# A change to a kernel

A Trainium2 kernel in Tile for eight cores. Each change is traced through the code before it is run; then its result is given, and at the end why.

## The inputs

From the reference program:

~~~python
D_MODEL = 1024
BATCH = 1
SEQ = 1024
DEPTH = 1
GRID_W = 64
CTX_LEN = 256
N_MOD = 6
EPS = 1e-6
NEG_INF = -1e30
HEAD_DIM = 64
NA_WIDTH = D_MODEL // 2
NA_HEADS = NA_WIDTH // HEAD_DIM
LRU_WIDTH = D_MODEL // 4
LRU_HEADS = 4
LRU_BLOCK = LRU_WIDTH // LRU_HEADS
SC_WIDTH = D_MODEL - NA_WIDTH - LRU_WIDTH
COL_Q = 0
COL_K = COL_Q + NA_WIDTH
COL_V = COL_K + NA_WIDTH
COL_RX = COL_V + NA_WIDTH
COL_RG = COL_RX + LRU_WIDTH
COL_SB = COL_RG + LRU_WIDTH
COL_SC = COL_SB + SC_WIDTH
COL_SX = COL_SC + SC_WIDTH
IN_WIDTH = COL_SX + SC_WIDTH
LRU_CONV = 4
LRU_CONV_LEFT = 2
RG_C = 8.0
SC_CONV = 3
SC_CONV_LEFT = 1
WIN_R = 8
WIN_C = 16
Q_COLS = 16
K_COLS = 32
N_EXPERTS = 16
N_GROUPS = 4
E_PER_GROUP = N_EXPERTS // N_GROUPS
TOP_K = 2
D_EXPERT = 512
kernel_name = 'hybrid_na_rglru_shortconv_moe_dit'
~~~

The reference program's inputs, by name, type and shape, before any split over the cores:

~~~text
x: bfloat16 [1, 1024, 1024]
c: bfloat16 [1, 1024]
ctx: bfloat16 [1, 256, 1024]
c_ctx: bfloat16 [1024]
w_ada: bfloat16 [1, 1024, 6144]
b_ada: bfloat16 [1, 6144]
norm_mix_g: bfloat16 [1, 1024]
w_in: bfloat16 [1, 1024, 2816]
lru_conv_w: bfloat16 [1, 4, 256]
lru_conv_b: bfloat16 [1, 256]
rg_w: bfloat16 [1, 2, 2, 4, 64, 64]
rg_b: bfloat16 [1, 2, 2, 256]
rg_lam: bfloat16 [1, 2, 256]
na_rpb: bfloat16 [1, 8, 15, 31]
sc_conv_w: bfloat16 [1, 3, 256]
sc_conv_b: bfloat16 [1, 256]
mix_out_g: bfloat16 [1, 1024]
w_out: bfloat16 [1, 1024, 1024]
norm_ffn_g: bfloat16 [1, 1024]
w_router: bfloat16 [1024, 16]
b_router: bfloat16 [16]
w_gate: bfloat16 [1, 16, 1024, 512]
w_up: bfloat16 [1, 16, 1024, 512]
w_down: bfloat16 [1, 16, 512, 1024]
final_g: bfloat16 [1024]
~~~

## The kernel

This version passes the check below. Parts that the changes do not touch are left out, as marked.

~~~python
import numpy as np
import ml_dtypes
import concourse.bass as bass
from concourse import mybir
A = mybir.AluOpType
F = mybir.ActivationFunctionType
X = mybir.AxisListType.X
bf = mybir.dt.bfloat16
f32 = mybir.dt.float32
ALL = ("core_a", "core_b", "hbm")
G8 = [list(range(8))]
CAP = 48
# ... lines 13 to 34 left out
KC0 = [0, 8, 24, 32]
COLCLS = [0, 1, 1, 2]
def _consts():
    b16 = lambda a: np.ascontiguousarray(a).astype(ml_dtypes.bfloat16)
    ident = np.eye(128)
# ... lines 40 to 49 left out
    pack = b16(np.concatenate([ident, upper, grp, iota, addi], axis=1))
    sel = np.zeros((8, 128, 64))
# ... lines 52 to 56 left out
    for rh in range(2):
        for cb in (0, 1, 3):
            m = np.full((8, 16, 12, 32), NEG)
            for r_ in range(8):
                row = rh * 8 + 7 - r_
                r0 = min(max(row - 4, 0), 8)
                for c_ in range(16):
                    col = cb * 16 + 15 - c_
                    c0 = min(max(col - 8, 0), 48)
                    for j in range(12):
                        kr = rh * 4 + j
                        if r0 <= kr < r0 + 8:
                            lo = c0 - KC0[cb]
# ... lines 70 to 72 left out
def kernel(tc, ins, outs):
    nc = tc.nc
    V, S, P, T, Y = nc.vector, nc.scalar, nc.gpsimd, nc.tensor, nc.sync
    pid = nc.sync.partition_id()
    pack_np, sel_np, masks_np = _consts()
    pack_d = nc.inline_tensor(pack_np, name="k_pack")
    sel_d = nc.inline_tensor(sel_np, name="k_sel")
    masks_d = nc.inline_tensor(masks_np, name="k_masks")
# ... lines 81 to 84 left out
    with tc.sbuf_pool(name="per", bufs=1) as per, tc.psum_pool(name="ps", bufs=2) as ps:
        def mm():
            return ps.tile([128, 512], f32, tag="mm", name="mm")
        def big():
            return ps.tile([128, 1024], f32, tag="s", name="s")
        def tt():
            return ps.tile([128, 1024], bf, tag="t", name="t")
        def tf():
            return ps.tile([128, 512], f32, tag="t", name="tf")
        x_sb = per.tile([128, 1024], bf, name="x_sb")
# ... lines 95 to 101 stand in the diff
        g5b = per.tile([128, 1024], bf, name="g5b")
        vT = per.tile([128, 64], f32, name="vT")
        mhalf = per.tile([128, 1], f32, name="mhalf")
        wrA = per.tile([128, 8, 16], f32, name="wrA")
        cb16 = per.tile([128, 16], f32, name="cb16")
        yr = per.tile([128, 8, 128], f32, name="yr")
        ident = pack[:, 0:128]
        upper = pack[:, 128:256]
# ... lines 110 to 112 left out
        V.memset(mhalf[:], -0.5)
        identf = per.tile([128, 128], f32, name="identf")
        with tc.sbuf_pool(name="ea", bufs=1) as ea:
            with tc.sbuf_pool(name="e0", bufs=1) as e0:
                ctx_sb = e0.tile([32, 1024], bf, name="ctx_sb")
                vr = e0.tile([64, 128], bf, name="vr")
                vr2 = e0.tile([16, 128], bf, name="vr2")
                wi_raw = e0.tile([128, 2816], bf, name="wi_raw")
# ... lines 121 to 130 stand in the diff
                S.dma_start(out=vr[24:32, :], in_=ins["norm_mix_g"][0].rearrange("(a b) -> a b", b=128))
                S.dma_start(out=vr[32:40, :], in_=ins["norm_ffn_g"][0].rearrange("(a b) -> a b", b=128))
                og = ins["mix_out_g"][0]
# ... lines 134 to 167 stand in the diff
                S.activation(junk[0:32, :], ctx_sb[:], F.Square, accum_out=ms[0:32, 1:2])
                for (n, i) in ((128, 0), (32, 1)):
                    V.tensor_scalar(out=rs[0:n, i : i + 1], in0=ms[0:n, i : i + 1], scalar1=1 / 1024, scalar2=1e-6, op0=A.mult, op1=A.add)
                    P.tensor_tensor(out=rs[0:n, i : i + 1], in0=rs[0:n, i : i + 1], in1=mhalf[0:n, :], op=A.pow)
                pt = tt()
                pc = tt()
# ... lines 174 to 220 stand in the diff
                S.activation(th[:], vT[:, 0:16], F.Tanh, scale=0.5)
                V.tensor_scalar(out=th[:], in0=th[:], scalar1=1.0, scalar2=0.5, op0=A.add, op1=A.mult)
                V.tensor_tensor(out=condf[:], in0=th[:], in1=vT[:, 0:16], op=A.mult)
                V.tensor_copy(cond[:, 0, :], condf[:])
                V.tensor_tensor(out=cond[:, 1, :], in0=condf[:], in1=cond[:, 0, :], op=A.subtract)
                condv = cond[:].rearrange("p a (w k) -> p k a w", w=2)
                pm = mm()
                for m in range(6):
# ... lines 229 to 263 stand in the diff
                bu2 = ea.tile([128, 5], f32, name="bu2")
                for (n, c0, c1) in ((0, 0, 4), (64, 4, 5)):
                    V.tensor_copy(bu2[n:128, c0:c1], pb[n:128, 0:10].rearrange("p (i a) -> p a i", a=2)[:, 0, c0:c1])
                    V.tensor_tensor(out=bu[n:128, c0:c1], in0=bu2[n:128, c0:c1], in1=pb[n:128, 0:10].rearrange("p (i a) -> p a i", a=2)[:, 1, c0:c1], op=A.add)
                m48b = ea.tile([128, 24], bf, name="m48b")
                V.tensor_copy(m48b[:], m48[:, 0, 24:48])
                gfb = e0.tile([128, 1024], bf, name="gfb")
                Y.dma_start(out=gfb[:], in_=ins["norm_ffn_g"][0].partition_broadcast(128))
                for ci, (dst, lo) in enumerate(((g2b, 16), (shb2, 24), (afb, 32), (g5b, 40))):
                    pr = big()
                    for k in range(8):
                        if ci == 0:
                            T.matmul(pr[:, k * 128 : k * 128 + 128], lhsT=m48[:, 0, lo + k : lo + k + 1].to_broadcast([128, 128]), rhs=identf[:], start=True, stop=True)
                        else:
                            T.matmul(pr[:, k * 128 : k * 128 + 128], lhsT=m48b[:, lo - 24 + k : lo - 23 + k].to_broadcast([128, 128]), rhs=ident, start=True, stop=True)
                    for h in range(2):
                        o_ = slice(h * 512, h * 512 + 512)
                        if ci == 2:
                            V.scalar_tensor_tensor(out=afb[:, o_], in0=pr[:, o_], scalar=1.0, in1=gfb[:, o_], op0=A.add, op1=A.mult)
# ... lines 283 to 291 stand in the diff
                sb_ = e1.tile([32, 1024], f32, name="sb_")
                CX = e1.tile([32, 1026], f32, name="CX")
                ysend = e1.tile([128, 1024], f32, name="ysend")
                for t_, a, b in ((RXs, 0, 2), (RXs, 1026, 1027), (RXc, 0, 2), (RXc, 258, 259), (CX, 0, 1), (CX, 1025, 1026)):
                    P.memset(t_[:, a:b], 0.0)
                def proj(out, w, c0, c1, rhs):
                    for z in range(2):
                        for k in range(8):
                            T.matmul(out, lhsT=w[:, z, k, c0:c1], rhs=rhs(k), start=z == 0 and k == 0, stop=z == 1 and k == 7)
# ... lines 301 to 315 stand in the diff
                for i in (1, 0, 2):
                    for h in range(2):
                        t0 = h * 512
                        pu = mm()
                        proj(pu[:], wl, i * 128, i * 128 + 128, lambda k: xk(k)[:, h * 4 : h * 4 + 4, 0:128])
                        ut = wk.tile([128, 512], f32, name="ut")
                        V.tensor_tensor(
                            out=ut[:].rearrange("p (r t) -> p r t", t=128),
                            in0=pu[:].rearrange("p (r t) -> p r t", t=128),
                            in1=rsr[:, h * 4 : h * 4 + 4, 0:128],
# ... lines 326 to 368 stand in the diff
                rgw = e1.tile([128, 2, 2, 32], bf, name="rgw")
                for z in range(2):
                    for g in range(2):
                        Y.dma_start(out=rgw[z * 64 : z * 64 + 64, g], in_=ins["rg_w"][0].rearrange("d g h c e -> g (h c) d e")[g])
                hb = e1.tile([64, 2], f32, name="hb")
                V.tensor_scalar(out=hb[:], in0=v2[0:64, 5:7], scalar1=0.5, scalar2=None, op0=A.mult)
                sp = e1.tile([64, 4], f32, name="sp")
                lam = v2[0:64, 7:8]
# ... lines 377 to 417 left out
                hh = ti
                V.tensor_tensor_scan(hh[:], aa[:], bb[:], 0.0, A.mult, A.add)
                hr = bb[0:32, 0:1024]
                S.copy(hr, hh[32:64, 256:1280][:, ::-1])
                P.tensor_tensor(out=hr, in0=hr, in1=hh[0:32, 256:1280], op=A.add)
                V.tensor_tensor(out=ysend[64:96, :], in0=hr, in1=gel[:], op=A.mult)
                sc = e1.tile([32, 1024], f32, name="sc")
                V.tensor_scalar(out=sc[:], in0=CX[:, 0:1024], scalar1=v2[0:32, 8:9], scalar2=v2[0:32, 11:12], op0=A.mult, op1=A.add)
# ... lines 426 to 478 stand in the diff
            P.tensor_copy(wrf[:], wrb[:])
            af = ea.tile([128, 8], f32, name="af")
            V.scalar_tensor_tensor(out=af[:], in0=m48[:, 0, 32:40], scalar=1.0, in1=vT[:, 32:40], op0=A.add, op1=A.mult)
            P.tensor_tensor(out=wrA[:], in0=wrf[:], in1=af[:].unsqueeze(2).to_broadcast([128, 8, 16]), op=A.mult)
            brt = ea.tile([1, 16], bf, name="brt")
            Y.dma_start(out=brt[:], in_=ins["b_router"][:].unsqueeze(0))
            pcr = mm()
            for k in range(8):
                T.matmul(pcr[0:1, 0:16], lhsT=m48[:, 0, 24 + k : 25 + k], rhs=wrf[:, k, :], start=k == 0, stop=k == 7)
            crow = ea.tile([1, 16], f32, name="crow")
            V.tensor_tensor(out=crow[:], in0=pcr[0:1, 0:16], in1=brt[:], op=A.add)
            onesf = ea.tile([1, 128], f32, name="onesf")
            V.memset(onesf[:], 1.0)
            pcr2 = mm()
            T.matmul(pcr2[:, 0:16], lhsT=onesf[:], rhs=crow[:], start=True, stop=True)
# ... lines 494 to 505 stand in the diff
            V.tensor_tensor(out=y2[:], in0=yr[:], in1=yr[:], op=A.mult)
            pg = mm()
            for r in range(8):
                T.matmul(pg[:, 0:128], lhsT=grpf[:], rhs=y2[:, r, :], start=r == 0, stop=r == 7)
            rg = la.tile([128, 128], f32, name="rg")
            V.tensor_scalar(out=rg[:], in0=pg[:, 0:128], scalar1=1e-6, scalar2=None, op0=A.add)
            P.tensor_tensor(out=rg[:], in0=rg[:], in1=mhalf[:].to_broadcast([128, 128]), op=A.pow)
            yh = la.tile([128, 2, 8, 128], bf, name="yh")
# ... lines 514 to 522 left out
            x1 = la.tile([128, 1024], f32, name="x1")
            for h in range(2):
                o_ = slice(h * 512, h * 512 + 512)
# ... lines 526 to 577 left out
            xg = []
            for hf in range(2):
                xd = la.tile([128, 8, 4, 2 * CAP], bf, name=f"xd{hf}")
                for d4 in range(4):
# ... lines 582 to 585 left out
                    for h in range(2):
                        src = pd[:, h * 512 : h * 512 + 8 * CAP].rearrange("p (s f) -> p s f", s=4)
# ... lines 588 to 593 left out
                with tc.collective(replica_groups=G8, shared_outs=[xg_[:]], sems=1) as cc:
                    (recv,) = cc.sems
                    inc = cc.remote_dma_broadcast_einops(xg_[:], xd[:].rearrange("p s d f -> p s (d f)"), remote_sem=recv, rearrange="R p S f -> S p R f")
                    cc.wait_inc(recv, inc, acquire=[xg_[:]])
# ... lines 598 to 600 left out
            for j in range(2):
# ... lines 602 to 606 left out
                )
                for t in range(NSL):
                    i = j * NSL + t
                    T.transpose(pw[:, i * 128 : i * 128 + 128], Dw[:, j, t].rearrange("p r s -> p (r s)"), ident)
            Wt = la.tile([128, 2 * NSL, 128], bf, name="Wt")
            V.tensor_copy(Wt[:].rearrange("p a b -> p (a b)"), pw[:, 0 : 2 * NSL * 128])
            yg = []
            for j in range(2):
# ... lines 615 to 624 stand in the diff
                        out=hid[:, m].rearrange("p t r s -> p r t s"),
                        in0=sg[:].rearrange("p (r t s) -> p r t s", r=8, s=16),
                        in1=pgu[:, 512 : 512 + 8 * CAP].rearrange("p (r t s) -> p r t s", r=8, s=16),
                        op=A.mult,
                    )
                ye = la.tile([128, NSL, 1024], bf, name=f"ye{j}")
                for t in range(NSL):
                    for h in range(2):
# ... lines 633 to 640 left out
                with tc.collective(replica_groups=G8, shared_outs=[yg_[:]], sems=1) as cc:
                    (recv,) = cc.sems
                    inc = cc.remote_dma_broadcast_einops(
                        yg_[:].rearrange("p t d -> p (t d)"), ye[:].rearrange("p t d -> p (t d)"), remote_sem=recv, rearrange="R (S a) f -> S (R a) f"
                    )
                    cc.wait_inc(recv, inc, acquire=[yg_[:]])
                yg.append(yg_)
            pf = big()
            for h in range(2):
                for i in range(2 * NSL):
# ... lines 651 to 657 stand in the diff
            ob = la.tile([128, 1024], bf, name="ob")
            V.scalar_tensor_tensor(out=ob[:], in0=x2[:], scalar=st[:, 6:7], in1=fgb[:], op0=A.mult, op1=A.mult)
            oe = la.tile([128, 8, 1024], bf, name="oe")
            with tc.collective(replica_groups=G8, shared_outs=[oe[:]], sems=1) as cc:
                (recv,) = cc.sems
                inc = cc.remote_dma_broadcast_einops(oe[:], ob[:], remote_sem=recv, repeat="R p f -> S p R f")
                cc.wait_inc(recv, inc, acquire=[oe[:]])
            Y.dma_start(out=outs[0][0].rearrange("(r p) d -> p r d", p=128), in_=oe[:])
~~~

## The check

Each version is built for the chip and then run in the instruction-level simulator with its race detector on. The run must end, and the outputs must be finite and agree with the reference within bounds. A version can fail by a data race, a semaphore race, a deadlock, NaN or inf, wrong values, a read of memory that it has not written, or a refusal by the build. The simulator fills memory that was never written with NaN and refuses most reads of bytes that still belong to an earlier tile. Tile gives a tile its slot at its first write; tiles of one tag take their slots in the order in which the code first writes them, while other ready work may be reordered; a deadlock over slots is found when the kernel is built.

## Change 1, to the kernel above

~~~diff
--- before.py
+++ after.py
@@ -95,7 +95,7 @@
         pack = per.tile([128, pack_np.shape[1]], bf, name="pack")
         wo = per.tile([128, 8, 1024], bf, name="wo")
         wg = per.tile([128, 2, 8, 512], bf, name="wg")
-        wu = per.tile([128, 2, 8, 512], bf, name="wu")
+        wu0 = per.tile([128, 8, 512], bf, name="wu0")
         g2b = per.tile([128, 1024], f32, name="g2b")
         shb2 = per.tile([128, 1024], bf, name="shb2")
         afb = per.tile([128, 1024], bf, name="afb")
@@ -121,10 +121,17 @@
                 wa = e0.tile([128, 8, 768], bf, name="wa")
                 sel = ea.tile([128, 64], bf, name="sel")
                 P.memset(vr[:], 0.0)
+                rs = ea.tile([128, 2], f32, name="rs")
+                V.memset(rs[:], 0.0)
                 P.memset(vr2[:], 0.0)
+                Y.dma_start(out=pack[:, 0:128], in_=pack_d[:, 0:128])
                 Y.dma_start(out=x_sb[:], in_=ins["x"][0])
                 Y.dma_start(out=ctx_sb[:], in_=ins["ctx"][0])
-                Y.dma_start(out=pack[:], in_=pack_d[:])
+                wav = ins["w_ada"][0].rearrange("(k p) n -> p k n", p=128)
+                Y.dma_start(out=wa[:, 0:4], in_=wav[:, 0:4])
+                Y.dma_start(out=wa[:, 4:8], in_=wav[:, 4:8])
+                Y.dma_start(out=wi_raw[:], in_=ins["w_in"][0])
+                Y.dma_start(out=pack[:, 128:], in_=pack_d[:, 128:])
                 S.dma_start(out=vr[0:8, :], in_=ins["c"][0].rearrange("(a b) -> a b", b=128))
                 S.dma_start(out=vr[8:16, :], in_=ins["c_ctx"][:].rearrange("(a b) -> a b", b=128))
                 S.dma_start(out=vr[16:22, :], in_=ins["b_ada"][0].rearrange("(a b) -> a b", b=128))
@@ -134,34 +141,7 @@
                 S.dma_start(out=vr[40:48, 0:64], in_=og[0:512].rearrange("(a b) -> a b", b=64))
                 S.dma_start(out=vr[40:48, 64:96], in_=og[512:768].rearrange("(a b) -> a b", b=32))
                 S.dma_start(out=vr[40:48, 96:128], in_=og[768:1024].rearrange("(a b) -> a b", b=32))
-                Y.dma_start(out=wi_raw[:], in_=ins["w_in"][0])
-                Y.dma_start(out=wa[:], in_=ins["w_ada"][0].rearrange("(k p) n -> p k n", p=128))
-                for z in (0, 64):
-                    P.dma_start(out=vr2[0:4, z : z + 64], in_=ins["lru_conv_w"][0])
-                    P.dma_start(out=vr2[4:5, z : z + 64], in_=ins["lru_conv_b"][:])
-                    P.dma_start(out=vr2[5:7, z : z + 64].rearrange("g (d c) -> g d c", d=2), in_=ins["rg_b"][0].rearrange("d g c -> g d c"))
-                    P.dma_start(out=vr2[7:8, z : z + 64].rearrange("g (d c) -> g d c", d=2), in_=ins["rg_lam"][:])
-                P.dma_start(out=vr2[8:11, 0:32], in_=ins["sc_conv_w"][0])
-                P.dma_start(out=vr2[11:12, 0:32], in_=ins["sc_conv_b"][:])
-                Y.dma_start(out=sel[:], in_=sel_d[bass.ds(pid, 1)].rearrange("a p f -> (a p) f"))
-                rb = e0.tile([1, 832], bf, name="rb")
-                V.memset(rb[:], 0.0)
-                Y.dma_start(out=rb[:, 160:640].rearrange("a (r c) -> a r c", c=32)[:, :, 0:31], in_=ins["na_rpb"][0])
-                rb_d = nc.dram_tensor("rb_d", [832], bf)
-                Y.dma_start(out=rb_d[:].unsqueeze(0), in_=rb[:])
-                mk = e0.tile([128, 6, 384], bf, name="mk")
-                tb = ea.tile([128, 6, 384], bf, name="tb")
-                Y.dma_start(out=mk[:], in_=masks_d[:])
-                for rh in range(2):
-                    for cc, off in enumerate((0, -8, -16)):
-                        base = 160 + 32 * (rh * 4 - rh * 8 + 7 - 7) + off + 15 - 15
-                        Y.dma_start(
-                            out=tb[:, rh * 3 + cc, :],
-                            in_=bass.AP(rb_d[:].tensor, base, [[32, 8], [1, 16], [1, 384]]),
-                        )
-                P.tensor_tensor(out=tb[:], in0=tb[:], in1=mk[:], op=A.add)
                 ms = ea.tile([128, 2], f32, name="ms")
-                rs = ea.tile([128, 2], f32, name="rs")
                 junk = e0.tile([128, 1024], bf, name="junk")
                 V.tensor_copy(identf[:], ident)
                 S.activation(junk[:], x_sb[:], F.Square, accum_out=ms[:, 0:1])
@@ -174,47 +154,18 @@
                 for k in range(8):
                     T.transpose(pt[:, k * 128 : k * 128 + 128], x_sb[:, k * 128 : k * 128 + 128], ident)
                     T.transpose(pc[:, k * 32 : k * 32 + 32], ctx_sb[:, k * 128 : k * 128 + 128], ident[0:32, 0:32])
-                xT = []
+                xs, xT = [], []
                 for h in range(2):
-                    xs = e0.tile([128, 4, 160], bf, name=f"xs{h}")
-                    V.tensor_copy(xs[:, :, 0:128], pt[:, h * 512 : h * 512 + 512].rearrange("p (k t) -> p k t", t=128))
-                    S.copy(xs[:, :, 128:160], pc[:, h * 128 : h * 128 + 128].rearrange("p (k t) -> p k t", t=32))
-                    xr = ea.tile([128, 8, 640], bf, name=f"xr{h}")
-                    with tc.collective(replica_groups=G8, shared_outs=[xr[:]], sems=1) as cc:
-                        (recv,) = cc.sems
-                        inc = cc.remote_dma_broadcast_einops(xr[:], xs[:].rearrange("p k t -> p (k t)"), remote_sem=recv, repeat="R p f -> S p R f")
-                        cc.wait_inc(recv, inc, acquire=[xr[:]])
-                    xT.append(xr)
-                prs = mm()
-                T.matmul(prs[:, 0:128], lhsT=rs[:, 0:1].to_broadcast([128, 128]), rhs=identf[:], start=True, stop=True)
-                T.matmul(prs[:, 128:160], lhsT=rs[0:32, 1:2].to_broadcast([32, 128]), rhs=identf[0:32, 0:32], start=True, stop=True)
-                rsb = e0.tile([128, 160], f32, name="rsb")
-                V.tensor_copy(rsb[:], prs[:, 0:160])
-                rsr = ea.tile([128, 8, 160], f32, name="rsr")
-                with tc.collective(replica_groups=G8, shared_outs=[rsr[:]], sems=1) as cc:
-                    (recv,) = cc.sems
-                    inc = cc.remote_dma_broadcast_einops(rsr[:], rsb[:], remote_sem=recv, repeat="R p f -> S p R f")
-                    cc.wait_inc(recv, inc, acquire=[rsr[:]])
+                    xs_ = e0.tile([128, 4, 160], bf, name=f"xs{h}")
+                    V.tensor_copy(xs_[:, :, 0:128], pt[:, h * 512 : h * 512 + 512].rearrange("p (k t) -> p k t", t=128))
+                    S.copy(xs_[:, :, 128:160], pc[:, h * 128 : h * 128 + 128].rearrange("p (k t) -> p k t", t=32))
+                    xs.append(xs_)
+                    xT.append(ea.tile([128, 8, 640], bf, name=f"xr{h}"))
                 def xk(k):
                     return xT[k // 4][:, :, (k % 4) * 160 : (k % 4) * 160 + 160]
-                ws = e0.tile([128, 8, 384], bf, name="ws")
-                V.tensor_copy(ws[:, :, 0:192].rearrange("p s (j c) -> p s j c", j=3), wi_raw[:, 0:1536].rearrange("p (j s c) -> p s j c", j=3, s=8))
-                V.tensor_copy(
-                    ws[:, :, 192:256].rearrange("p (h t) c -> p h t c", t=2),
-                    wi_raw[:, 1536:1792].rearrange("p (h c) -> p h c", c=64).unsqueeze(2).to_broadcast([128, 4, 2, 64]),
-                )
-                V.tensor_copy(ws[:, :, 256:384].rearrange("p s (j c) -> p s j c", j=4), wi_raw[:, 1792:2816].rearrange("p (j s c) -> p s j c", j=4, s=8))
-                wr = e0.tile([128, 8, 384], bf, name="wr")
-                with tc.collective(replica_groups=G8, shared_outs=[wr[:]], sems=1) as cc:
-                    (recv,) = cc.sems
-                    inc = cc.remote_dma_broadcast_einops(wr[:], ws[:], remote_sem=recv, rearrange="R p S f -> S p R f")
-                    cc.wait_inc(recv, inc, acquire=[wr[:]])
                 pv = tt()
                 T.transpose(pv[:, 0:64], vr[:], ident[0:64, 0:64])
-                T.transpose(pv[:, 64:80], vr2[:], ident[0:16, 0:16])
                 V.tensor_copy(vT[:], pv[:, 0:64])
-                v2 = ea.tile([128, 16], f32, name="v2")
-                V.tensor_copy(v2[:], pv[:, 64:80])
                 th = ea.tile([128, 16], f32, name="th")
                 condf = ea.tile([128, 16], f32, name="condf")
                 cond = ea.tile([128, 2, 16], bf, name="cond")
@@ -229,35 +180,87 @@
                     for k in range(8):
                         T.matmul(pm[:, 4 * m : 4 * m + 4], lhsT=wa[:, k, m * 128 : m * 128 + 128], rhs=condv[:, k], start=k == 0, stop=k == 7)
                 msend = ea.tile([128, 12], f32, name="msend")
-                V.tensor_copy(msend[:].rearrange("p (w m) -> p w m", w=2), pm[:, 0:24].rearrange("p (m a w) -> p a w m", a=2, w=2)[:, 0])
-                V.tensor_tensor(out=msend[:].rearrange("p (w m) -> p w m", w=2), in0=msend[:].rearrange("p (w m) -> p w m", w=2), in1=pm[:, 0:24].rearrange("p (m a w) -> p a w m", a=2, w=2)[:, 1], op=A.add)
-                V.tensor_tensor(
-                    out=msend[:].rearrange("p (w m) -> p w m", w=2),
-                    in0=msend[:].rearrange("p (w m) -> p w m", w=2),
-                    in1=vT[:, 16:22].unsqueeze(1).to_broadcast([128, 2, 6]),
-                    op=A.add,
+                mv = msend[:].rearrange("p (w m) -> p w m", w=2)
+                pmv = pm[:, 0:24].rearrange("p (m a w) -> p a w m", a=2, w=2)
+                V.tensor_tensor(out=mv, in0=pmv[:, 0], in1=vT[:, 16:22].unsqueeze(1).to_broadcast([128, 2, 6]), op=A.add)
+                V.tensor_tensor(out=mv, in0=mv, in1=pmv[:, 1], op=A.add)
+                ws = e0.tile([128, 8, 384], bf, name="ws")
+                for (o, lo) in ((0, 512), (64, 1024)):
+                    V.tensor_copy(ws[:, :, o : o + 64], wi_raw[:, lo : lo + 512].rearrange("p (s c) -> p s c", s=8))
+                S.activation(ws[:, :, 128:192], wi_raw[:, 0:512].rearrange("p (s c) -> p s c", s=8), F.Copy, scale=0.125)
+                S.copy(
+                    ws[:, :, 192:256].rearrange("p (h t) c -> p h t c", t=2),
+                    wi_raw[:, 1536:1792].rearrange("p (h c) -> p h c", c=64).unsqueeze(2).to_broadcast([128, 4, 2, 64]),
                 )
+                V.tensor_copy(ws[:, :, 256:384].rearrange("p s (j c) -> p s j c", j=4), wi_raw[:, 1792:2816].rearrange("p (j s c) -> p s j c", j=4, s=8))
+                wr = e0.tile([128, 8, 384], bf, name="wr")
                 mr = ea.tile([128, 8, 12], f32, name="mr")
-                with tc.collective(replica_groups=G8, shared_outs=[mr[:]], sems=1) as cc:
-                    (recv,) = cc.sems
-                    inc = cc.remote_dma_broadcast_einops(mr[:], msend[:], remote_sem=recv, repeat="R p f -> S p R f")
-                    cc.wait_inc(recv, inc, acquire=[mr[:]])
+                rsg = ea.tile([128, 8, 2], f32, name="rsg")
+                with tc.collective(replica_groups=G8, shared_outs=[xT[0][:], xT[1][:], wr[:], mr[:], rsg[:]], sems=5) as cc:
+                    AG = "R p f -> S p R f"
+                    i0 = cc.remote_dma_broadcast_einops(xT[0][:], xs[0][:].rearrange("p k t -> p (k t)"), remote_sem=cc.sems[0], repeat=AG)
+                    i1 = cc.remote_dma_broadcast_einops(rsg[:], rs[:], remote_sem=cc.sems[1], repeat=AG)
+                    i2 = cc.remote_dma_broadcast_einops(mr[:], msend[:], remote_sem=cc.sems[2], repeat=AG)
+                    i3 = cc.remote_dma_broadcast_einops(wr[:], ws[:], remote_sem=cc.sems[3], rearrange="R p S f -> S p R f")
+                    i4 = cc.remote_dma_broadcast_einops(xT[1][:], xs[1][:].rearrange("p k t -> p (k t)"), remote_sem=cc.sems[4], repeat=AG)
+                    cc.wait_inc(cc.sems[0], i0, acquire=[xT[0][:]])
+                    cc.wait_inc(cc.sems[1], i1, acquire=[rsg[:]])
+                    cc.wait_inc(cc.sems[2], i2, acquire=[mr[:]])
+                    cc.wait_inc(cc.sems[3], i3, acquire=[wr[:]])
+                    cc.wait_inc(cc.sems[4], i4, acquire=[xT[1][:]])
+                for z in (0, 64):
+                    Y.dma_start(out=vr2[0:4, z : z + 64], in_=ins["lru_conv_w"][0])
+                    Y.dma_start(out=vr2[4:5, z : z + 64], in_=ins["lru_conv_b"][:])
+                    Y.dma_start(out=vr2[5:7, z : z + 64].rearrange("g (d c) -> g d c", d=2), in_=ins["rg_b"][0].rearrange("d g c -> g d c"))
+                    Y.dma_start(out=vr2[7:8, z : z + 64].rearrange("g (d c) -> g d c", d=2), in_=ins["rg_lam"][:])
+                Y.dma_start(out=vr2[8:11, 0:32], in_=ins["sc_conv_w"][0])
+                Y.dma_start(out=vr2[11:12, 0:32], in_=ins["sc_conv_b"][:])
+                Y.dma_start(out=sel[:], in_=sel_d[bass.ds(pid, 1)].rearrange("a p f -> (a p) f"))
+                rb = e0.tile([1, 832], bf, name="rb")
+                V.memset(rb[:], 0.0)
+                Y.dma_start(out=rb[:, 160:640].rearrange("a (r c) -> a r c", c=32)[:, :, 0:31], in_=ins["na_rpb"][0])
+                rb_d = nc.dram_tensor("rb_d", [832], bf)
+                Y.dma_start(out=rb_d[:].unsqueeze(0), in_=rb[:])
+                mk = ea.tile([128, 6, 384], bf, name="mk")
+                tb = ea.tile([128, 6, 384], bf, name="tb")
+                Y.dma_start(out=mk[:], in_=masks_d[:])
+                for rh in range(2):
+                    for cc, off in enumerate((0, -8, -16)):
+                        base = 160 + 32 * (rh * 4 - rh * 8 + 7 - 7) + off + 15 - 15
+                        Y.dma_start(
+                            out=tb[:, rh * 3 + cc, :],
+                            in_=bass.AP(rb_d[:].tensor, base, [[32, 8], [1, 16], [1, 384]]),
+                        )
+                rsr = ea.tile([128, 8, 160], f32, name="rsr")
+                for h in range(2):
+                    prs = mm()
+                    for r in range(4):
+                        T.matmul(prs[:, r * 128 : r * 128 + 128], lhsT=rsg[:, h * 4 + r, 0:1].to_broadcast([128, 128]), rhs=identf[:], start=True, stop=True)
+                    S.copy(rsr[:, h * 4 : h * 4 + 4, 0:128], prs[:].rearrange("p (r t) -> p r t", t=128))
+                prs = mm()
+                for r in range(8):
+                    T.matmul(prs[:, r * 32 : r * 32 + 32], lhsT=rsg[0:32, r, 1:2].to_broadcast([32, 128]), rhs=identf[0:32, 0:32], start=True, stop=True)
+                S.copy(rsr[:, :, 128:160], prs[:, 0:256].rearrange("p (r t) -> p r t", t=32))
                 m48 = ea.tile([128, 2, 48], f32, name="m48")
                 V.tensor_copy(m48[:].rearrange("p w (r m) -> p r w m", r=8), mr[:].rearrange("p r (w m) -> p r w m", w=2))
+                pv = tt()
+                T.transpose(pv[:, 0:16], vr2[:], ident[0:16, 0:16])
+                v2 = ea.tile([128, 16], f32, name="v2")
+                V.tensor_copy(v2[:], pv[:, 0:16])
                 am = ea.tile([128, 2, 8], f32, name="am")
                 shb = ea.tile([128, 2, 8, 2], bf, name="shb")
                 V.scalar_tensor_tensor(out=am[:], in0=m48[:, :, 8:16], scalar=1.0, in1=vT[:, 24:32].unsqueeze(1).to_broadcast([128, 2, 8]), op0=A.add, op1=A.mult)
                 V.tensor_copy(shb[:, :, :, 0], m48[:, :, 0:8])
                 V.tensor_tensor(out=shb[:, :, :, 1], in0=m48[:, :, 0:8], in1=shb[:, :, :, 0], op=A.subtract)
                 wl = ea.tile([128, 2, 8, 384], bf, name="wl")
-                wc = ea.tile([128, 2, 8, 192], bf, name="wc")
+                wc = ea.tile([128, 2, 8, 256], bf, name="wc")
                 for k in range(8):
-                    S.activation(wc[:, 0, k, :], wr[:, k, 64:256], F.Copy, scale=am[:, 1, k : k + 1])
-                    V.scalar_tensor_tensor(out=wc[:, 1, k, :], in0=wr[:, k, 64:256], scalar=am[:, 1, k : k + 1], in1=wc[:, 0, k, :], op0=A.mult, op1=A.subtract)
+                    S.activation(wc[:, 0, k, :], wr[:, k, 0:256], F.Copy, scale=am[:, 1, k : k + 1])
+                    V.scalar_tensor_tensor(out=wc[:, 1, k, :], in0=wr[:, k, 0:256], scalar=am[:, 1, k : k + 1], in1=wc[:, 0, k, :], op0=A.mult, op1=A.subtract)
                     S.activation(wl[:, 0, k, :], wr[:, k, :], F.Copy, scale=am[:, 0, k : k + 1])
                     V.scalar_tensor_tensor(out=wl[:, 1, k, :], in0=wr[:, k, :], scalar=am[:, 0, k : k + 1], in1=wl[:, 0, k, :], op0=A.mult, op1=A.subtract)
                 pb = mm()
-                for i, (lo, n, w) in enumerate(((0, 128, 0), (128, 128, 0), (256, 128, 0), (64, 128, 1), (192, 64, 1))):
+                for i, (lo, n, w) in enumerate(((0, 128, 0), (128, 128, 0), (256, 128, 0), (0, 128, 1), (192, 64, 1))):
                     for k in range(8):
                         T.matmul(pb[128 - n : 128, 2 * i : 2 * i + 2], lhsT=wr[:, k, lo : lo + n], rhs=shb[:, w, k, :], start=k == 0, stop=k == 7)
                 bu = ea.tile([128, 5], f32, name="bu")
@@ -283,9 +286,16 @@
                         else:
                             S.copy(dst[:, o_], pr[:, o_])
             with tc.sbuf_pool(name="e1", bufs=1, reuse_waits="tile") as e1, tc.sbuf_pool(name="wk", bufs=2, reuse_waits="tile") as wk:
-                QT = e1.tile([64, 8, 128], f32, name="QT")
-                KT = e1.tile([64, 1280], f32, name="KT")
-                VT = e1.tile([64, 1280], f32, name="VT")
+                Qhh = e1.tile([128, 8, 128], bf, name="Qhh")
+                Qlo = e1.tile([64, 8, 128], bf, name="Qlo")
+                Kst = e1.tile([128, 1280], bf, name="Kst")
+                KW = e1.tile([128, 4, 16, 32], bf, name="KW")
+                VW = e1.tile([64, 4, 16, 32], f32, name="VW")
+                VTc = e1.tile([64, 256], f32, name="VTc")
+                ones = e1.tile([128, 128], bf, name="ones")
+                VO = e1.tile([128, 18, 128], f32, name="VO")
+                P.memset(ones[:], 1.0)
+                P.memset(VO[:, :, 64:128], 1.0)
                 RXs = e1.tile([128, 1027], bf, name="RXs")
                 RXc = e1.tile([128, 259], bf, name="RXc")
                 gel = e1.tile([32, 1024], f32, name="gel")
@@ -301,15 +311,18 @@
                 def split(dst, src, bias):
                     S.activation(dst[64:128], src, F.Identity, bias=bias)
                     V.scalar_tensor_tensor(out=dst[0:64], in0=src, scalar=bias, in1=dst[64:128], op0=A.add, op1=A.subtract)
+                def ksplit(t0, n, ut, bias):
+                    S.activation(Kst[0:64, t0 : t0 + n], ut[0:64, 0:n], F.Identity, bias=bias)
+                    V.scalar_tensor_tensor(out=Kst[64:128, t0 : t0 + n], in0=ut[0:64, 0:n], scalar=bias, in1=Kst[0:64, t0 : t0 + n], op0=A.add, op1=A.subtract)
                 rsc = rsr[:, :, 128:160]
                 pu = mm()
                 proj(pu[:, 0:256], wc, 0, 128, lambda k: xk(k)[:, :, 128:160])
                 ut = wk.tile([128, 512], f32, name="ut")
                 V.tensor_tensor(out=ut[:, 0:256].rearrange("p (r t) -> p r t", t=32), in0=pu[:, 0:256].rearrange("p (r t) -> p r t", t=32), in1=rsc, op=A.mult)
-                S.activation(KT[:, 1024:1280], ut[0:64, 0:256], F.Identity, bias=bu[0:64, 3:4])
-                P.tensor_scalar(out=VT[:, 1024:1280], in0=ut[64:128, 0:256], scalar1=bu[64:128, 3:4], scalar2=None, op0=A.add)
+                ksplit(1024, 256, ut, bu[0:64, 3:4])
+                P.tensor_scalar(out=VTc[:], in0=ut[64:128, 0:256], scalar1=bu[64:128, 3:4], scalar2=None, op0=A.add)
                 pu = mm()
-                proj(pu[64:128, 0:256], wc, 128, 192, lambda k: xk(k)[:, :, 128:160])
+                proj(pu[64:128, 0:256], wc, 192, 256, lambda k: xk(k)[:, :, 128:160])
                 ut = wk.tile([128, 512], f32, name="ut")
                 V.tensor_tensor(out=ut[64:128, 0:256].rearrange("p (r t) -> p r t", t=32), in0=pu[64:128, 0:256].rearrange("p (r t) -> p r t", t=32), in1=rsc[64:128], op=A.mult)
                 split(RXc[:, 2:258], ut[64:128, 0:256], bu[64:128, 4:5])
@@ -326,43 +339,42 @@
                             op=A.mult,
                         )
                         bi = bu[:, i : i + 1]
-                        if i == 0:
+                        if i == 1:
+                            qv = lambda t_: t_[0:64, h * 4 : h * 4 + 4, :][:, :, ::-1].rearrange("p b (r c) -> p r b c", c=16)
+                            uq = ut[0:64, :].rearrange("p (r b c) -> p r b c", r=8, b=4)
+                            S.activation(qv(Qhh), uq, F.Identity, bias=bi[0:64])
                             for cb in range(4):
-                                V.tensor_scalar(
-                                    out=QT[:, h * 4 + cb, :][:, ::-1].rearrange("p (r c) -> p r c", c=16),
-                                    in0=ut[0:64, :].rearrange("p (r c) -> p r c", c=64)[:, :, cb * 16 : cb * 16 + 16],
-                                    scalar1=bi[0:64],
-                                    scalar2=0.125,
+                                rv = lambda t_: t_[0:64, h * 4 + cb, :][:, ::-1].rearrange("p (r c) -> p r c", c=16)
+                                V.scalar_tensor_tensor(out=rv(Qlo), in0=uq[:, :, cb, :], scalar=bi[0:64], in1=rv(Qhh), op0=A.add, op1=A.subtract)
+                            P.tensor_copy(Qhh[64:128, h * 4 : h * 4 + 4, :], Qhh[0:64, h * 4 : h * 4 + 4, :])
+                            split(RXs[:, 2 + t0 : 514 + t0], ut[64:128, :], bi[64:128])
+                        elif i == 0:
+                            ksplit(t0, 512, ut, bi[0:64])
+                            for cb in range(4):
+                                P.tensor_scalar(
+                                    out=VW[:, cb, h * 8 : h * 8 + 8, :],
+                                    in0=ut[64:128, :].rearrange("p (r c) -> p r c", c=64)[:, :, KC0[cb] : KC0[cb] + 32],
+                                    scalar1=bi[64:128],
+                                    scalar2=None,
                                     op0=A.add,
-                                    op1=A.mult,
                                 )
-                            S.activation(KT[:, t0 : t0 + 512], ut[64:128, :], F.Identity, bias=bi[64:128])
-                        elif i == 1:
-                            P.tensor_scalar(out=VT[:, t0 : t0 + 512], in0=ut[0:64, :], scalar1=bi[0:64], scalar2=None, op0=A.add)
-                            split(RXs[:, 2 + t0 : 514 + t0], ut[64:128, :], bi[64:128])
                         else:
                             S.activation(gel[:, t0 : t0 + 512], ut[0:32, :], F.Gelu_apprx_tanh, bias=bi[0:32])
                             P.tensor_scalar(out=sb_[:, t0 : t0 + 512], in0=ut[32:64, :], scalar1=bi[32:64], scalar2=None, op0=A.add)
                             scs = e1.tile([128, 512], f32, name="scs")
                             S.activation(scs[96:128, :], ut[64:96, :], F.Identity, bias=bi[64:96])
                             V.scalar_tensor_tensor(out=CX[:, 1 + t0 : 513 + t0], in0=ut[96:128, :], scalar=bi[96:128], in1=scs[96:128, :], op0=A.add, op1=A.mult)
-                Vl = e1.tile([128, 16, 64], f32, name="Vl")
-                Vc = e1.tile([128, 2, 64], f32, name="Vc")
-                VTg = VT[:, 0:1024].rearrange("p (r c) -> p r c", c=64)
-                for hf in range(2):
+                for g3 in range(5):
                     pv1 = tf()
-                    for i_ in range(8):
-                        i = hf * 8 + i_
-                        cb, g = i // 4, i % 4
-                        if g == 0:
-                            VW = wk.tile([64, 16, 32], f32, name="VW")
-                            P.tensor_copy(VW[:], VTg[:, :, KC0[cb] : KC0[cb] + 32])
-                        T.transpose(pv1[:, i_ * 64 : i_ * 64 + 64], VW[:, g * 4 : g * 4 + 4, :].rearrange("p r c -> p (r c)"), identf[0:64, 0:64])
-                    V.tensor_copy(Vl[:, hf * 8 : hf * 8 + 8, :].rearrange("p a b -> p (a b)"), pv1[:])
-                pv2 = tf()
-                for i in range(2):
-                    T.transpose(pv2[:, i * 64 : i * 64 + 64], VT[:, 1024 + i * 128 : 1152 + i * 128], identf[0:64, 0:64])
-                V.tensor_copy(Vc[:].rearrange("p a b -> p (a b)"), pv2[:, 0:128])
+                    n8 = 4 if g3 < 4 else 2
+                    for i_ in range(n8):
+                        src = VW[:, g3, i_ * 4 : i_ * 4 + 4, :].rearrange("p r c -> p (r c)") if g3 < 4 else VTc[:, i_ * 128 : i_ * 128 + 128]
+                        T.transpose(pv1[:, i_ * 64 : i_ * 64 + 64], src, identf[0:64, 0:64])
+                    V.tensor_copy(VO[:, g3 * 4 : g3 * 4 + n8, 0:64], pv1[:, 0 : n8 * 64].rearrange("p (a b) -> p a b", b=64))
+                Kg = Kst[:, 0:1024].rearrange("p (r c) -> p r c", c=64)
+                for cb in range(4):
+                    P.tensor_copy(KW[:, cb], Kg[:, :, KC0[cb] : KC0[cb] + 32])
+                V.tensor_tensor(out=tb[:], in0=tb[:], in1=mk[:], op=A.add)
                 diag = e1.tile([128, 4, 128], bf, name="diag")
                 for k in range(4):
                     P.tensor_scalar(out=diag[:, k, :], in0=addi, scalar1=v2[:, k : k + 1], scalar2=None, op0=A.mult)
@@ -426,53 +438,69 @@
                 for k in (1, 2):
                     V.scalar_tensor_tensor(out=sc[:], in0=CX[:, k : k + 1024], scalar=v2[0:32, 8 + k : 9 + k], in1=sc[:], op0=A.mult, op1=A.add)
                 V.tensor_tensor(out=ysend[96:128, :], in0=sc[:], in1=sb_[:], op=A.mult)
-                KTg = KT[:, 0:1024].rearrange("p (r c) -> p r c", c=64)
-                yn = e1.tile([128, 8, 64], f32, name="yn")
-                for rh in range(2):
-                    for cb in range(4):
-                        q = QT[:, rh * 4 + cb, :]
-                        s = big()
-                        T.matmul(s[:, 0:384], lhsT=q, rhs=KTg[:, rh * 4 : rh * 4 + 12, KC0[cb] : KC0[cb] + 32], start=True, stop=False)
-                        T.matmul(s[:, 0:384], lhsT=ident, rhs=tb[:, rh * 3 + COLCLS[cb], :], start=False, stop=True)
-                        T.matmul(s[:, 384:512], lhsT=q, rhs=KT[:, 1024:1152], start=True, stop=True)
-                        T.matmul(s[:, 512:640], lhsT=q, rhs=KT[:, 1152:1280], start=True, stop=True)
-                        nm = wk.tile([128, 1], f32, name="nm")
-                        sm = wk.tile([128, 1], f32, name="sm")
-                        V.tensor_reduce(out=nm[:], in_=s[:, 0:640], axis=X, op=A.max, negate=True)
-                        pp = wk.tile([128, 640], f32, name="pp")
-                        S.activation(pp[:], s[:, 0:640], F.Exp, bias=nm[:], accum_out=sm[:])
-                        V.reciprocal(sm[:], sm[:])
-                        pT = tf()
-                        pT2 = mm()
-                        pTs = wk.tile([128, 640], f32, name="pTs")
-                        for b in range(5):
-                            d_ = pT[:, b * 128 : b * 128 + 128] if b < 4 else pT2[:, 0:128]
-                            T.transpose(d_, pp[:, b * 128 : b * 128 + 128], identf[:])
-                        V.tensor_copy(pTs[:, 0:512], pT[:])
-                        S.copy(pTs[:, 512:640], pT2[:, 0:128])
-                        y = mm()
-                        for b in range(5):
-                            v_ = Vl[:, cb * 4 + rh + b, :] if b < 3 else Vc[:, b - 3, :]
-                            T.matmul(y[:, 0:64], lhsT=pTs[:, b * 128 : b * 128 + 128], rhs=v_, start=b == 0, stop=b == 4)
-                        V.tensor_scalar(out=yn[:, rh * 4 + cb, :], in0=y[:, 0:64], scalar1=sm[:], scalar2=None, op0=A.mult)
-                pY = big()
+                def scores(i):
+                    rh, cb = i // 4, i % 4
+                    s = big()
+                    win = Kg[:, rh * 4 : rh * 4 + 12, KC0[cb] : KC0[cb] + 32]
+                    T.matmul(s[:, 0:384], lhsT=Qhh[:, i, :], rhs=win, start=True, stop=False)
+                    T.matmul(s[:, 0:384], lhsT=Qlo[:, i, :], rhs=win[0:64], start=False, stop=False)
+                    T.matmul(s[:, 0:384], lhsT=ident, rhs=tb[:, rh * 3 + COLCLS[cb], :], start=False, stop=True)
+                    for o in (384, 512):
+                        T.matmul(s[:, o : o + 128], lhsT=Qhh[:, i, :], rhs=Kst[:, 640 + o : 768 + o], start=True, stop=False)
+                        T.matmul(s[:, o : o + 128], lhsT=Qlo[:, i, :], rhs=Kst[0:64, 640 + o : 768 + o], start=False, stop=True)
+                    nm = wk.tile([128, 1], f32, name="nm")
+                    V.tensor_reduce(out=nm[:], in_=s[:, 0:640], axis=X, op=A.max, negate=True)
+                    dg = wk.tile([128, 128], bf, name="dg")
+                    V.tensor_scalar(out=dg[:], in0=ident, scalar1=nm[:], scalar2=None, op0=A.mult)
+                    return dg
+                def attend(i, dg, yp):
+                    rh, cb = i // 4, i % 4
+                    s = big()
+                    for b in range(5):
+                        kb = KW[:, cb, (rh + b) * 4 : (rh + b) * 4 + 4, :].rearrange("p r c -> p (r c)") if b < 3 else Kst[:, 640 + b * 128 : 768 + b * 128]
+                        o_ = s[:, b * 128 : b * 128 + 128]
+                        T.matmul(o_, lhsT=kb, rhs=Qhh[:, i, :], start=True, stop=False)
+                        T.matmul(o_, lhsT=kb[0:64], rhs=Qlo[:, i, :], start=False, stop=False)
+                        if b < 3:
+                            T.matmul(o_, lhsT=tb[:, rh * 3 + COLCLS[cb], b * 128 : b * 128 + 128], rhs=ident, start=False, stop=False)
+                        T.matmul(o_, lhsT=ones[:], rhs=dg[:], start=False, stop=True)
+                    pT = wk.tile([128, 640], f32, name="pT")
+                    S.activation(pT[:], s[:, 0:640], F.Exp)
+                    for b in range(5):
+                        v_ = VO[:, cb * 4 + rh + b, :] if b < 3 else VO[:, 13 + b, :]
+                        T.matmul(yp[:, cb * 128 : cb * 128 + 128], lhsT=v_, rhs=pT[:, b * 128 : b * 128 + 128], start=b == 0, stop=b == 4)
+                dgs = [scores(0)]
                 for i in range(8):
-                    T.transpose(pY[0:64, i * 128 : i * 128 + 128], yn[:, i, :], identf[:])
-                for rh in range(2):
-                    V.tensor_copy(
-                        ysend[0:64, rh * 512 : rh * 512 + 512].rearrange("p (r b c) -> p b r c", r=8, b=4),
-                        pY[0:64, rh * 512 : rh * 512 + 512].rearrange("p (b x) -> p b x", b=4)[:, :, ::-1].rearrange("p b (r c) -> p b r c", c=16),
-                    )
+                    if i % 4 == 0:
+                        yp = mm()
+                    if i < 7:
+                        dgs.append(scores(i + 1))
+                    attend(i, dgs[i], yp)
+                    if i % 4 == 3:
+                        rh = i // 4
+                        rc = wk.tile([64, 512], f32, name="rc")
+                        V.reciprocal(rc[:], yp[64:128, :])
+                        V.tensor_tensor(
+                            out=ysend[0:64, rh * 512 : rh * 512 + 512].rearrange("p (r b c) -> p b r c", r=8, b=4),
+                            in0=yp[0:64, :].rearrange("p (b x) -> p b x", b=4)[:, :, ::-1].rearrange("p b (r c) -> p b r c", c=16),
+                            in1=rc[:].rearrange("p (b x) -> p b x", b=4)[:, :, ::-1].rearrange("p b (r c) -> p b r c", c=16),
+                            op=A.mult,
+                        )
                 dbg("d_ysend", ysend[:], [128, 1024], f32)
                 with tc.collective(replica_groups=G8, shared_outs=[yr[:]], sems=1) as cc:
                     (recv,) = cc.sems
                     inc = cc.remote_dma_broadcast_einops(yr[:], ysend[:], remote_sem=recv, rearrange="R p (S f) -> S p R f")
                     cc.wait_inc(recv, inc, acquire=[yr[:]])
+            V.tensor_copy(wo[:, 0, 0:1], bu[:, 0:1])
+            V.tensor_copy(wu0[:, 0, 0:1], bu[:, 0:1])
+            for j in range(2):
+                V.tensor_copy(wg[:, j, 0, 0:1], bu[:, 0:1])
             for (a, n, lo) in ((0, 64, 0), (64, 32, 512), (96, 32, 768)):
                 Y.dma_start(out=wo[a : a + n], in_=ins["w_out"][0, lo : lo + 8 * n].rearrange("(r p) d -> p r d", p=n))
             for j in range(2):
                 Y.dma_start(out=wg[:, j], in_=ins["w_gate"][0, j].rearrange("(k p) n -> p k n", p=128))
-                Y.dma_start(out=wu[:, j], in_=ins["w_up"][0, j].rearrange("(k p) n -> p k n", p=128))
+                if j == 0:
+                    Y.dma_start(out=wu0[:], in_=ins["w_up"][0, 0].rearrange("(k p) n -> p k n", p=128))
             wrb = ea.tile([128, 8, 16], bf, name="wrb")
             wrf = ea.tile([128, 8, 16], f32, name="wrf")
             Y.dma_start(out=wrb[:], in_=ins["w_router"][:].rearrange("(k p) e -> p k e", p=128))
@@ -494,12 +522,12 @@
             V.tensor_copy(cb16[:], pcr2[:, 0:16])
         with tc.sbuf_pool(name="la", bufs=1, reuse_waits="tile") as la, tc.sbuf_pool(name="lw", bufs=2, reuse_waits="tile") as lw:
             wd = la.tile([128, 8, 1024], bf, name="wd")
+            wu1 = la.tile([128, 8, 512], bf, name="wu1")
+            Y.dma_start(out=wu1[:], in_=ins["w_up"][0, 1].rearrange("(k p) n -> p k n", p=128))
             fgb = la.tile([128, 1024], bf, name="fgb")
             for j in range(2):
                 Y.dma_start(out=wd[:, 4 * j : 4 * j + 4], in_=ins["w_down"][0, j].rearrange("(k p) n -> p k n", p=128))
             Y.dma_start(out=fgb[:], in_=ins["final_g"][:].partition_broadcast(128))
-            for r in range(8):
-                P.tensor_tensor(out=wd[:, r, :], in0=wd[:, r, :], in1=g5b[:], op=A.mult)
             y2 = la.tile([128, 8, 128], f32, name="y2")
             grpf = la.tile([128, 128], f32, name="grpf")
             P.tensor_copy(grpf[:], grp)
@@ -615,10 +643,10 @@
                 hid = la.tile([128, 4, NSL, 8, 16], bf, name=f"hid{j}")
                 for m in range(4):
                     pgu = big()
-                    for w_, o in ((wg, 0), (wu, 512)):
+                    for w_, o in ((wg[:, j], 0), ((wu0, wu1)[j], 512)):
                         for k in range(8):
                             d0 = (k % 4) * 2 * CAP + j * CAP
-                            T.matmul(pgu[:, o : o + 8 * CAP], lhsT=w_[:, j, k, m * 128 : m * 128 + 128], rhs=xg[k // 4][:, :, d0 : d0 + CAP], start=k == 0, stop=k == 7)
+                            T.matmul(pgu[:, o : o + 8 * CAP], lhsT=w_[:, k, m * 128 : m * 128 + 128], rhs=xg[k // 4][:, :, d0 : d0 + CAP], start=k == 0, stop=k == 7)
                     sg = lw.tile([128, 8 * CAP], bf, name="sg")
                     S.activation(sg[:], pgu[:, 0 : 8 * CAP], F.Silu)
                     V.tensor_tensor(
@@ -651,7 +679,9 @@
                     T.matmul(pf[:, h * 512 : h * 512 + 512], lhsT=Wt[:, i, :], rhs=yg[i // NSL][:, i % NSL, h * 512 : h * 512 + 512], start=i == 0, stop=i == 2 * NSL - 1)
             x2 = la.tile([128, 1024], f32, name="x2")
             for h in range(2):
-                V.tensor_tensor(out=x2[:, h * 512 : h * 512 + 512], in0=pf[:, h * 512 : h * 512 + 512], in1=x1[:, h * 512 : h * 512 + 512], op=A.add)
+                o_ = slice(h * 512, h * 512 + 512)
+                V.tensor_tensor(out=x2[:, o_], in0=pf[:, o_], in1=g5b[:, o_], op=A.mult)
+                V.tensor_tensor(out=x2[:, o_], in0=x2[:, o_], in1=x1[:, o_], op=A.add)
             S.activation(jk[:], x2[:], F.Square, accum_out=st[:, 5:6])
             V.tensor_scalar(out=st[:, 6:7], in0=st[:, 5:6], scalar1=1 / 1024, scalar2=1e-6, op0=A.mult, op1=A.add)
             P.tensor_tensor(out=st[:, 6:7], in0=st[:, 6:7], in1=mhalf[:], op=A.pow)
~~~

### Trace

1. The diff, hunk by hunk.
 - `wu` [128,2,8,512] becomes `wu0` [128,8,512] in `per`.
 - `rs` moves up and is zeroed. `pack` and `wa` load in pieces. `w_in` loads earlier.
 - The `vr2`, `sel`, `rb`, `mk`, `tb` loads move below the collective. `mk` goes to `ea`.
 - Four or five separate collectives become one with five semaphores. The raw `rs` is gathered as `rsg`, and `rsr` is built locally.
 - `ws` columns become K, V, Q×0.125, RX. `wc` grows to 256 columns, and the `pb` starts change.
 - QT/KT/VT become Qhh, Qlo, Kst, KW, VW, VTc, VO, ones.
 - Attention is computed transposed, with `dg` and `yp`.
 - One-column writes precede the wo/wu0/wg loads. `wu1` lives in `la`. The g5b multiply moves from `wd` to `x2`.

2. Are all bytes of `rs` written before being sent? `V.memset(rs[:], 0.0)` covers 128×2. The `(128,0)` and `(32,1)` steps then overwrite their parts, and rows 32 to 127 of column 1 stay 0. `rsg` is read as `rsg[0:32, r, 1:2]` for context. Closed.

3. `pack[:, 0:128]` serves `ident` and `pack[:, 128:]` serves the rest, so together they cover the tile. `wa` halves 0:4 and 4:8 cover k 0..7. The `vr` loads stay on S and end with the same writes.

4. Collective: can one increment satisfy another's wait? Sends i0..i4 carry `cc.sems[0]`..`[4]`, and each wait uses its own index and the matching tile. Sources are `xs[0]`, `rs`, `msend`, `ws`, `xs[1]`, all written above the block: `ws` columns 0:64, 64:128, 128:192, 192:256, 256:384 are complete. The five outputs are listed in `shared_outs`. None of the sources needs an output of the same block, so no wait cycle appears. The later `for cc, off` rebinds `cc` only after the block ends.

5. `msend`: `mv = pmv[:,0] + vT[:,16:22]`, then `+ pmv[:,1]`. Each instruction has one PSUM input, as the Trainium skill's PSUM page requires of VectorE. Shapes are [128,2,6] throughout, and the sum equals the old three-step one.

6. `rsr`: with h=0, r=0, `lhsT` is rs of core 0 broadcast and `rhs` the identity, so out[m,n] = rs[n]. Four matmuls fill 512 columns of one bank, all closed groups. h=1 fills ranks 4..7. Context: eight 32-column results fill 256 columns, copied to `rsr[:, :, 128:160]`. Everything later read from `rsr` is written.

7. `vr2`: `P.memset` precedes the Y loads, then transpose into `pv[:, 0:16]` and copy to `v2`. The first printed `v2` use comes later (`hb`, `diag`). Closed.

8. Column mapping. `wl` tile i=0 is columns 0:128 = K,V; i=1 is Q,RX; i=2 is unchanged. `pb` uses starts 0, 128, 256, then (0,128,1) for context K,V and (192,64,1) for RX in rows 64:128. `proj(..., wc, 192, 256)` matches RX, since `wc` holds columns 0:256. Q's 0.125 sits in `wr`, hence in both `wl` and the bias `bu[:,1]`; the old `(q+b)*0.125` is reproduced.

9. The i loop runs 1, 0, 2. For i=1, h=0: `qv(Qhh)` writes blocks 0..3 reversed within 128, and `uq` is [64,8,4,16]. `Qlo` is written per cb from `uq` minus `Qhh`; both start at partition 0. `P.tensor_copy` fills rows 64:128 with the hi part. For h=1, blocks 4..7. For i=0: `ksplit` writes hi in 0:64 and lo in 64:128; its two tensor inputs start at partition 0, one quadrant, which avoids the differing-start case the Trainium skill's VectorE page warns of. `VW[:, cb, h*8:h*8+8]` takes eight rows and 32 columns, KC0 up to 32, ending at 64. In bounds.

10. Are `VO` and `KW` whole? g3=0..3 write four entries each, 0..15; g3=4 writes 16 and 17 from `VTc`. Columns 64:128 are ones. `KW` copies all 16 rows for four cb. The largest index, rh=1, b=2, reads rows 12..15. `VO[:, 13+b]` gives 16, 17. Closed.

11. Scores: Qhh·Kst over 128 partitions gives qh·kh + qh·kl, and Qlo·kh is added. Columns 0:384 and 384:512 share bank 0; does the second `start` clear live bits? The first group has ended with `stop=True` and only its data is wanted, which the Trainium skill's PSUM page says a clear leaves alone. Column 512 begins bank 1. Offsets 640+384=1024 and 640+512=1152 match the context.

12. Attend: out[key,q]. `tb` block as lhsT with `ident` gives tb[q,key]. `ones` with `dg` gives nm[q] for all keys. `dg` is bf16, so nm is rounded; does that spoil the softmax? The same rounded value enters every key, and the denominator is the ones half of `VO` over the same exponentials, so it cancels. The overshoot is about max/256, far from overflow at ordinary scores. Groups in `s` run one after another, and so do those in `yp` (cb 0..3, 128 columns each).

13. Slots: `s` has two buffers. scores(0), scores(1), attend(0): the third waits for the reduce of the first, which depends on nothing later. scores(2) then waits for the exp of attend(0)'s predecessor slot, scores(1)'s reduce. `dg` has two: dg2 replaces dg0 after attend(0). `yp` is first written at i=0 and i=4, with no other `mm` tile inside. No cycle.

14. Output: `rc = 1/yp[64:128]` lands in partitions 0:64. The product has one PSUM and one SBUF operand, both reversed alike, and writes ysend [p,b,r,c] as before. Denominators are positive, since the maximal key gives about 1.

15. Late weights: the one-column copies read `bu[:,0:1]`, all 128 rows written by the `(0,0,4)` trip. The DMAs then overwrite them wholly: wo rows 64+32+32, `wu0`, both wg halves. `(wu0, wu1)[j]` has shape [128,8,512], and indexing drops j consistently. `wd` without g5b and `pf*g5b + x1` are the same algebra per output column.

16. Space. `per` loses 8192 bytes; `ea` gains mk 4608, wc 2048, rsg 64. e1/wk remove about 34.5 KiB (QT, KT, VT, Vl, Vc, yn, pp, pTs, wk VW) and add about 38.25 KiB (VO 9, VW 8, pT 5, KW 4, rc 4, others). Net is about +2.3 KiB in that phase, and `la` gains what `per` lost. The scan tiles are among lines left out, so the total cannot be formed.

17. Forecast: no printed line yields a fault. The riskiest new access is the transposed softmax with its bf16 `dg`, closed by the ones columns in `VO`, which divide out the rounding. What remains open is SBUF space in the e1 phase. A pass is expected.

Verdict before the run: it passes the check (chance of passing: 80 in 100).

### Result

The version passed the check.

## Why change 1 passed

A near version read memory that it had not written, or went out of bounds:

~~~text
concourse.bass_interp.WorkerFailure: Worker process crashed during simulation: 1 (exit code 1), 5 (exit code 1), 7 (exit code 1)
Worker 1 raised RuntimeError: Attempt to read data for sbuf tensor rs_148 (id: 28) accessed memory that's partially uninitialized
(The other workers' errors are in this exception's `raised`, and on stderr.)
~~~

From that version to this one:

~~~diff
--- before.py
+++ after.py
@@ -122,4 +122,6 @@
                 sel = ea.tile([128, 64], bf, name="sel")
                 P.memset(vr[:], 0.0)
+                rs = ea.tile([128, 2], f32, name="rs")
+                V.memset(rs[:], 0.0)
                 P.memset(vr2[:], 0.0)
                 Y.dma_start(out=pack[:, 0:128], in_=pack_d[:, 0:128])
@@ -141,5 +143,4 @@
                 S.dma_start(out=vr[40:48, 96:128], in_=og[768:1024].rearrange("(a b) -> a b", b=32))
                 ms = ea.tile([128, 2], f32, name="ms")
-                rs = ea.tile([128, 2], f32, name="rs")
                 junk = e0.tile([128, 1024], bf, name="junk")
                 V.tensor_copy(identf[:], ident)
@@ -456,13 +457,12 @@
                     rh, cb = i // 4, i % 4
                     s = big()
-                    T.matmul(s[:, 0:512], lhsT=ones[:], rhs=dg[:].unsqueeze(1).to_broadcast([128, 4, 128]), start=True, stop=False)
-                    T.matmul(s[:, 512:640], lhsT=ones[:], rhs=dg[:], start=True, stop=False)
                     for b in range(5):
                         kb = KW[:, cb, (rh + b) * 4 : (rh + b) * 4 + 4, :].rearrange("p r c -> p (r c)") if b < 3 else Kst[:, 640 + b * 128 : 768 + b * 128]
                         o_ = s[:, b * 128 : b * 128 + 128]
-                        T.matmul(o_, lhsT=kb, rhs=Qhh[:, i, :], start=False, stop=False)
-                        T.matmul(o_, lhsT=kb[0:64], rhs=Qlo[:, i, :], start=False, stop=b >= 3)
+                        T.matmul(o_, lhsT=kb, rhs=Qhh[:, i, :], start=True, stop=False)
+                        T.matmul(o_, lhsT=kb[0:64], rhs=Qlo[:, i, :], start=False, stop=False)
                         if b < 3:
-                            T.matmul(o_, lhsT=tb[:, rh * 3 + COLCLS[cb], b * 128 : b * 128 + 128], rhs=ident, start=False, stop=True)
+                            T.matmul(o_, lhsT=tb[:, rh * 3 + COLCLS[cb], b * 128 : b * 128 + 128], rhs=ident, start=False, stop=False)
+                        T.matmul(o_, lhsT=ones[:], rhs=dg[:], start=False, stop=True)
                     pT = wk.tile([128, 640], f32, name="pT")
                     S.activation(pT[:], s[:, 0:640], F.Exp)
~~~

The most breakable place is the new gather of the raw statistics: `i1 = cc.remote_dma_broadcast_einops(rsg[:], rs[:], ...)` reads all 128 × 2 elements of `rs`. The loop `for (n, i) in ((128, 0), (32, 1))` writes column 0 in full but column 1 only in rows 0 to 31. Rows 32 to 127 of column 1, 96 words, have no other writer than `V.memset(rs[:], 0.0)`. That line stands ahead of the `tensor_scalar` and `pow` writes, so the zeros do not replace results.

The near version declares `rs` after `ms` and has no memset. Its message names `rs_148` as "partially uninitialized". The reading instruction is not named; of the printed reads only the broadcast `i1`, which takes the whole tile, touches the unwritten rows. The other hunk, in `attend`, does not touch `rs`. The deciding rule, that a send such as `i1` must not read bytes never written, comes from the check and the message.

In the starting kernel `rs` was read only as `rs[:, 0:1]` and `rs[0:32, 1:2]`, both written. It sent `rsb`, whose 160 columns were copied whole from `prs`. The later reads here, `rsg[:, h * 4 + r, 0:1]` and `rsg[0:32, r, 1:2]`, never use the zeros; only the send needs them.

On a chip. No chip run of this version is shown, and a pass in the simulator leaves that open.

The trace in hindsight. The forecast was right. Step 2 decided it: it asked whether all bytes of `rs` are written before being sent and closed that with the memset, the line the near version lacks. Step 17 instead named "the transposed softmax with its bf16 `dg`" as riskiest; the near run points to `rs`.

Step 1's "Four or five separate collectives": there were five, two `xr`, `rsr`, `wr` and `mr`. Its "`w_in` loads earlier" holds against the loads on S and against `pack[:, 128:]`, but not against `wa`: on the Y queue `wi_raw` moved from ahead of `wa` to behind it. Step 13's "waits for the exp": scores(2) takes the slot of scores(1), whose reader is `V.tensor_reduce`; no exp is involved.

Step 16 rested on left-out lines. Its sums recount correctly (35328 bytes removed in the tiles it names, which leave out the tiny `sm`, 39168 added, net 2368 in that phase), and the result settles its doubt: the build found space.

To carry over. When a change sends a whole tile that was formerly read only in slices, check that every partition and column of it is written before the send, including those no receiver uses.
